# A change to a kernel

A Trainium2 kernel in Tile. Each change is traced through the code before it is run; then its result is given, and at the end why.

## The inputs

From the reference program:

~~~python
D_MODEL = 1024
BATCH = 1
SEQ = 512
DEPTH = 1
PLE_DIM = 256
D_FF = 2816
N_HEADS = 8
N_KV_HEADS = 2
HEAD_DIM = 64
HEADS_PER_GROUP = N_HEADS // N_KV_HEADS
NSA_WIDTH = N_HEADS * HEAD_DIM
KV_WIDTH = N_KV_HEADS * HEAD_DIM
S5_WIDTH = D_MODEL - NSA_WIDTH
S5_GROUP = 16
S5_GROUPS = S5_WIDTH // S5_GROUP
S5_STATE = 64
CMP_LEN = 32
CMP_STRIDE = 16
CMP_HIDDEN = 256
SEL_BLOCK = 64
SEL_TOPK = 16
WINDOW = 512
Q_BLOCK = 128
ROPE_THETA = 10000.0
RMS_EPS = 1e-6
NEG = -1e30
BIG = 1e9
IN_COLS = NSA_WIDTH + 6 * KV_WIDTH + 3 * N_HEADS + S5_WIDTH
kernel_name = "hybrid_nsa_s5_macaron_block"
~~~

The reference program's inputs, by name, type and shape:

~~~text
x: float32 [1, 512, 1024]
p: float32 [1, 1, 512, 256]
norm_ffn1: float32 [1, 1024]
ffn1_w1: float32 [1, 1024, 2816]
ffn1_w3: float32 [1, 1024, 2816]
ffn1_w2: float32 [1, 2816, 1024]
norm_mix: float32 [1, 1024]
w_in: float32 [1, 1024, 1816]
cmp_pe_k: float32 [1, 32, 64]
cmp_pe_v: float32 [1, 32, 64]
cmp_wk1: float32 [1, 2048, 256]
cmp_wk2: float32 [1, 256, 64]
cmp_wv1: float32 [1, 2048, 256]
cmp_wv2: float32 [1, 256, 64]
s5_a_re: float32 [1, 32, 64]
s5_a_im: float32 [1, 32, 64]
s5_log_dt: float32 [1, 32]
s5_b_re: float32 [1, 32, 64, 16]
s5_b_im: float32 [1, 32, 64, 16]
s5_c_re: float32 [1, 32, 16, 64]
s5_c_im: float32 [1, 32, 16, 64]
s5_d: float32 [1, 32, 16]
s5_w_glu: float32 [1, 512, 512]
s5_b_glu: float32 [1, 512]
w_out: float32 [1, 1024, 1024]
norm_ffn2: float32 [1, 1024]
ffn2_w1: float32 [1, 1024, 2816]
ffn2_w3: float32 [1, 1024, 2816]
ffn2_w2: float32 [1, 2816, 1024]
norm_ple: float32 [1, 1024]
w_ple_gate: float32 [1, 1024, 1024]
w_ple: float32 [1, 256, 1024]
norm_final: float32 [1024]
~~~

## The kernel

This version passes the check below. Parts that the changes do not touch are left out, as marked.

~~~python
import math
from contextlib import ExitStack
import numpy as np
import concourse.bass as bass
import concourse.tile as tile
from concourse import mybir
from concourse._compat import with_exitstack
F32 = mybir.dt.float32
FR = mybir.dt.float32r
BF = mybir.dt.bfloat16
I32 = mybir.dt.int32
AF = mybir.ActivationFunctionType
OP = mybir.AluOpType
AX = mybir.AxisListType
D_MODEL = 1024
SEQ = 512
PLE_DIM = 256
D_FF = 2816
KT = D_MODEL // 128
FT_N = D_FF // 128
CHUNKS = [range(0, 6), range(6, 12), range(12, 17), range(17, 22)]
UNIT = 1024
# ... lines 23 to 25 left out
NG = 32
GC = 4
# ... lines 28 to 38 left out
def _unit_widths():
    w = []
    def ffn():
        for kind, i in FFN_ORDER:
            w.extend([UNIT, UNIT] if kind == "up" else [UNIT] * len(CHUNKS[i]))
# ... lines 44 to 53 left out
UNIT_W = _unit_widths()
UNIT_OFF = np.concatenate([[0], np.cumsum(UNIT_W)]).tolist()
@with_exitstack
def block_kernel(ctx: ExitStack, tc: tile.TileContext, a: dict, out: bass.AP):
    nc = tc.nc
    V, S, G, PE = nc.vector, nc.scalar, nc.gpsimd, nc.tensor
    PS = bass.MemoryType.PSUM
    pers = ctx.enter_context(tc.tile_pool(name="pers", bufs=1))
    ring = ctx.enter_context(tc.tile_pool(name="ring", bufs=1))
    psum = ctx.enter_context(tc.tile_pool(name="psum", bufs=2, space=PS))
    dram = ctx.enter_context(tc.tile_pool(name="dram", bufs=1, space=bass.MemoryType.DRAM))
    def bank(tag, shape=(128, 512), dt=F32):
# ... lines 66 to 77 stand in the diff
    G.memset(ones, 1.0)
# ... lines 79 to 97 stand in the diff
        mm(o, wh, xl, False, False)
        mm(o, wl, xh, False, last)
    xpool = ctx.enter_context(tc.tile_pool(name="xpool", bufs=1))
    npool = ctx.enter_context(tc.tile_pool(name="npool", bufs=1))
    class Norm:
        def __init__(self, gi, split=True):
            self.gi = gi
            self.split = split
            if split:
# ... lines 107 to 158 stand in the diff
                        mm3(z[j], wu[j][0][:, sl], wu[j][1][:, sl], nrm.xh[:, k, :], nrm.xl[:, k, :],
                            k == 0, k == KT - 1)
                if not hasattr(nrm, "rb"):
                    nrm.finish()
                t1 = fp.tile([128, SEQ], F32, tag="t1", name="t1")
                V.tensor_tensor(t1, z[0], nrm.rb, OP.mult)
                S.activation(t1, t1, AF.Silu)
                t3 = fp.tile([128, SEQ], F32, tag="t3", name="t3")
# ... lines 167 to 173 left out
            def down(fl, last):
                n = len(fl)
                cur = None
                for m in range(KT):
                    o = bank("C")
                    for j, f in enumerate(fl):
# ... lines 180 to 182 left out
                        sl = slice(q * 128, (q + 1) * 128)
# ... lines 184 to 187 left out
            for kind, i in FFN_ORDER:
                if kind == "up":
                    up(i)
                    for _ in range(2):
                        if wait is not None and i >= wait:
                            wait = next(bg, None)
                else:
                    down(CHUNKS[i], i == len(CHUNKS) - 1)
    s5d = dram.tile([128, NG, 512], F32, tag="s5d", name="s5d")
# ... lines 197 to 216 stand in the diff
                xc, kk, f, p = (sp.tile([128, w], F32, tag=f"ex{i}", name=f"ex{i}") for i in range(4))
                ii = sp.tile([128, w], I32, tag="exi", name="exi")
                V.tensor_scalar(xc, src, 88.0, -87.0, OP.min, OP.max)
                V.tensor_scalar(kk, xc, LOG2E, MAGIC, OP.mult, OP.add)
# ... lines 221 to 231 left out
            def reduce_pi(x, k, ph, mult):
                V.tensor_scalar(k, ph, 1.0 / (mult * math.pi), MAGIC, OP.mult, OP.add)
                V.tensor_scalar(k, k, -MAGIC, None, OP.add)
                src = ph
                for c in PI:
                    V.scalar_tensor_tensor(x, k, -c * mult, src, OP.mult, OP.add)
                    src = x
# ... lines 239 to 248 left out
            J = 9
            ph, px, kk, z = t32("ph", J), t32("px", J), t32("pk", J), t32("pz", J)
            sn, cs = t32("sn", J), t32("cs", J)
# ... lines 252 to 338 left out
            gt = sp.tile([128, NG, 9, 16], F32, tag="big0", name="gt")
            cp = sp.tile([128, NG, 16], F32, name="cp")
            ct = sp.tile([128, NG, 16], F32, tag="bt", name="ct")
# ... lines 342 to 370 left out
            w1 = sp.tile([128, NG, 32], F32, tag="bx", name="w1")
            V.memset(tc_[:, :, 0:1], 1.0)
            V.memset(ts_[:, :, 0:1], 0.0)
            for j in range(6):
                n = 1 << j
                br = cs[:, 3 + j, :, None].to_broadcast([128, NG, n])
# ... lines 377 to 387 left out
            G.tensor_scalar(ts_, ts_, pos, None, OP.mult)
            nc.gpsimd.dma_start(sd, ts_)
    state = {}
    def feed_next(gi, split=True):
        def done(m):
            if m == 0:
                state["n"] = Norm(gi, split)
            state["n"].feed(m)
# ... lines 396 to 405 stand in the diff
        dump_h()
        return
    nm = state["n"]
    ud = dram.tile([512, 8, 64], F32, tag="ud", name="ud")
    yd = dram.tile([512, 8, 64], F32, tag="yd", name="yd")
    qd = dram.tile([64, 8, SEQ], F32, tag="qd", name="qd")
    kd = dram.tile([64, 4, SEQ], F32, tag="kd", name="kd")
    kcd = dram.tile([64, 2, SEQ], F32, tag="kcd", name="kcd")
    vcd = dram.tile([2, 64, SEQ], F32, tag="vcd", name="vcd")
    def mixer(ctx):
        mp = ctx.enter_context(tc.tile_pool(name="mix", bufs=1, reuse_waits="tile"))
        maskq = mp.tile([128, 128], BF, name="maskq")
        maskk = mp.tile([128, 128], BF, name="maskk")
        cmq = mp.tile([128, 4, 32], BF, name="cmq")
        cmk = mp.tile([32, SEQ], BF, name="cmk")
        for dst, n in ((maskq, "maskq"), (maskk, "maskk"), (cmq, "cmaskq"), (cmk, "cmaskk")):
            G.dma_start(dst, a[n])
        sel = mp.tile([48, 8], F32, name="sel")
# ... lines 424 to 428 left out
        w2 = mp.tile([128, 2, 2, 64], F32, name="w2")
        nc.scalar.dma_start(w2, a["cmp_w2"])
        bglu = mp.tile([128, 4], F32, name="bglu")
        nc.scalar.dma_start(bglu, a["b_glu"])
        KA = mp.tile([128, 4, SEQ], FR, name="KA")
        KB = mp.tile([128, 4, SEQ], FR, name="KB")
        KAc = mp.tile([128, 2, 32], FR, name="KAc")
        KBc = mp.tile([128, 2, 32], FR, name="KBc")
        VL = mp.tile([128, 4, 4, 128], FR, name="VL")
        VLc = mp.tile([32, 2, 128], FR, name="VLc")
        gp1 = mp.tile([128, 4, 24], F32, name="gp1")
        for br in range(2):
            V.tensor_copy(KB[64:112, 2 * br:2 * br + 2, :],
                          orow[:, br + 1:br + 2, None].to_broadcast([48, 2, SEQ]))
        zero = mp.tile([128, 64], F32, name="zero")
        G.memset(zero, 0.0)
        tp = ctx.enter_context(tc.tile_pool(name="tmp", bufs=1, reuse_waits="tile"))
        s5x = ExitStack()
        s5w = s5x.enter_context(tc.tile_pool(name="s5w", bufs=2, reuse_waits="tile"))
        V.tensor_copy(KBc[64:112], orow[:, 0:1, None].to_broadcast([48, 2, 32]))
# ... lines 449 to 463 stand in the diff
            V.tensor_tensor(ut.rearrange("p s c -> p c s"), o.rearrange("p (c s) -> p c s", s=8),
                            nm.rb.rearrange("p (c s) -> p c s", s=8), OP.mult)
            nc.sync.dma_start(ud[128 * m:128 * (m + 1)], ut)
        cosr = mp.tile([128, SEQ], F32, name="cosr")
        sinr = mp.tile([128, SEQ], F32, name="sinr")
        for i, t in enumerate((cosr, sinr)):
            raw = tp.tile([128, SEQ], F32, tag=f"r{i + 1}", name="rope")
            nc.scalar.dma_start(raw, a["rope"][:, i])
            V.tensor_tensor(t, raw, nm.rb, OP.mult)
        u8 = s5w.tile([128, NG, 64], F32, tag="u8", name="u8", bufs=1)
        for hf in range(2):
# ... lines 475 to 482 stand in the diff
            co, si = sc[:, :, 384:448], sc[:, :, 448:512]
            w = bank("C", (128, GC, 64))
            for g in range(GC):
                mm(w[:, g], sc[:, g, 0:128], u8[:, GC * j + g], True, True)
            t1, t2 = (s5w.tile([128, GC, 64], F32, tag=n, name=n) for n in ("t1", "t2"))
            V.tensor_tensor(t1, w, co, OP.mult)
            V.tensor_tensor(t2[64:128], w[0:64], si[0:64], OP.mult)
            V.tensor_tensor(t2[0:64], w[64:128], si[64:128], OP.mult)
            V.tensor_tensor(t1, t1, t2, OP.subtract)
            vv = s5w.tile([128, GC, 64], F32, tag="vv", name="vv")
            for g in range(GC):
                V.tensor_tensor_scan(vv[:, g], r8[:, GC * j + g:GC * j + g + 1].to_broadcast([128, 64]), t1[:, g],
# ... lines 495 to 497 left out
            G.tensor_tensor(x2[0:64], vv[64:128], si[64:128], OP.mult)
            V.tensor_tensor(x1, vv, co, OP.mult)
            xx = s5w.tile([128, GC, 64], F32, tag="xx", name="xx")
            G.memset(xx[:, :, 0:1], 0.0)
            V.tensor_tensor(xx[:, :, 1:64], x1[:, :, 0:63], x2[:, :, 0:63], OP.add)
            return sc, xx
        def s5_out(j, ysb, sc, xx):
            y = bank("D", (128, GC, 64))
# ... lines 506 to 521 stand in the diff
            for j in range(NCH):
                nxt = s5_in(j + 1) if j + 1 < NCH else None
                yield
                if j % 4 == 0:
                    ysb = s5w.tile([128, 16, 64], F32, tag="ysb", name="ysb", bufs=1)
                s5_out(j, ysb, *pend)
                if j % 4 == 3:
                    s5_back(j // 4, ysb)
                pend = nxt
                yield
# ... lines 532 to 545 left out
        def kq():
            yield from rotary(kd)
            for b in range(4):
                kf = mp.tile([128, SEQ], F32, tag="ra", name="kf", bufs=2)
                nc.sync.dma_start(kf[0:64], kd[:, b])
                nc.sync.dma_start(kf[64:128], kd[:, b])
                S.copy(KA[:, b], kf)
                V.tensor_tensor(KB[0:64, b], kf[0:64], KA[0:64, b].bitcast(F32), OP.subtract)
            yield from rotary(qd[:, 0:4])
            yield from rotary(qd[:, 4:8])
        def cmp_kv():
            o = proj()
            ta = mp.tile([128, SEQ], F32, tag="ra", name="ra", bufs=2)
            tb = tp.tile([128, SEQ], F32, tag="rb1", name="rb1")
            V.tensor_tensor(ta, o, cosr, OP.mult)
            V.tensor_tensor(tb[0:64], o[64:128], sinr[64:128], OP.mult)
            V.tensor_tensor(tb[64:128], o[0:64], sinr[0:64], OP.mult)
            V.tensor_tensor(ta[0:64], ta[0:64], tb[0:64], OP.subtract)
            V.tensor_tensor(ta[64:128], ta[64:128], tb[64:128], OP.add)
            for half in range(2):
                nc.sync.dma_start(kcd[32 * half:32 * half + 32].rearrange("r g t -> g r t"),
                                  ta[64 * half:64 * half + 64])
            yield
            o = proj()
            ta = mp.tile([128, SEQ], F32, tag="ra", name="ra", bufs=2)
            V.tensor_tensor(ta, o, nm.rb, OP.mult)
# ... lines 572 to 578 stand in the diff
                for k in range(KT):
                    wt = wv[k // 3]
                    sl = slice((k % 3) * 280, (k % 3) * 280 + 280)
                    xs = slice(b * 128, (b + 1) * 128)
                    mm(ov, nm.xh[:, k, xs], wt[0][:, sl], k == 0, False)
                    mm(ov, nm.xh[:, k, xs], wt[1][:, sl], False, False)
                    mm(ov, nm.xl[:, k, xs], wt[0][:, sl], False, k == KT - 1)
                r1 = nm.ri[:, b:b + 1]
                pv = o[:, 0:256].rearrange("p (r d) -> p r d", r=4)
                S.activation(VL[:, b, :, 0:64], pv, AF.Copy, scale=r1)
                V.scalar_tensor_tensor(VL[:, b, :, 64:128], pv, r1, VL[:, b, :, 0:64].bitcast(F32),
# ... lines 590 to 638 stand in the diff
                o = bank("A")
# ... lines 640 to 651 stand in the diff
                S.copy(hv_, nat)
                V.tensor_tensor(ol[:, 4 + m].rearrange("p (c t) -> p c t", t=8), nat, hv_.bitcast(F32), OP.subtract)
                yield
        def out_half(ks, done=None):
            n = len(ks)
            for m in range(KT):
                o = bank("A")
                for j, k in enumerate(ks):
                    q = (m * n + j) % 8
                    if q == 0:
                        wu = unit()
                    sl = slice(q * 128, (q + 1) * 128)
                    mm3(o, wu[0][:, sl], wu[1][:, sl], oh[:, k], ol[:, k], j == 0, j == n - 1)
                V.tensor_tensor(h[:, m], h[:, m], o, OP.add)
# ... lines 666 to 676 stand in the diff
                nc.sync.dma_start(qf[64:128], qd[:, hs, tq])
                S.activation(QA[:, hs], qf, AF.Copy, scale=0.125)
# ... lines 679 to 686 stand in the diff
                    kv = 2 * (br - 1) + hd // 4
                    s_ = bank("B")[:, :nk]
# ... lines 689 to 724 stand in the diff
            for g in range(2):
                hs = slice(4 * g, 4 * g + 4)
                qa = QA[:, hs].rearrange("p h q -> p (h q)")
                qbv = QB[0:112, hs].rearrange("p h q -> p (h q)")
                po = bank("D")
                blocks = [(0, 0)] + [(br, kb) for kb in range(qb + 1) for br in (1, 2)]
                for i, (br, kb) in enumerate(blocks):
                    st = bank("C")
                    if br == 0:
                        n = 32
                        mm(st[:n], KAc[:, g], qa, True, False)
                        mm(st[:n], KBc[0:112, g], qbv, False, False)
                        mm(st[:n], identb[:n, :n], cmk[:, None, tq].to_broadcast([n, 4, 128]), False, True)
                        vl = VLc[:, g]
                    else:
                        n = 128
                        kv = 2 * (br - 1) + g
                        ks = slice(kb * 128, (kb + 1) * 128)
                        mm(st, KA[:, kv, ks], qa, True, False)
                        mm(st, KB[0:112, kv, ks], qbv, False, kb < qb)
# ... lines 745 to 756 stand in the diff
                    mm(po, vl, eh[:n], i == 0, last)
                    if not i:
                        mm(po[0:64], vl[:, 0:64], el[:n], False, False, skip_group_check=True)
                    yield
                t = ap_.tile([64, 2, 2, 128], F32, tag="pt", name="pt", bufs=1)
                S.copy(t.rearrange("p a b q -> p (a b q)"), po[64:128])
                o2 = ap_.tile([128, 2, 128], F32, tag="o2", name="o2")
# ... lines 764 to 768 left out
        def chain(*gs):
            for g in gs:
                yield from g
        def weave(*gens):
            n = max(c for _, c in gens)
            done = [0] * len(gens)
            for i in range(n):
                for j, (g, c) in enumerate(gens):
                    while done[j] * n < (i + 1) * c:
                        next(g, None)
                        done[j] += 1
        def drain(g):
            for _ in g:
                pass
# ... lines 783 to 809 stand in the diff
    if DEBUG_STOP == "mix":
        dump_h()
        return
    ffn(state["n"], feed_next(3))
    ng = state["n"]
    with tc.tile_pool(name="gate", bufs=2, reuse_waits="tile") as gp:
        pp = gp.tile([128, 2, SEQ], F32, tag="pp", name="pp", bufs=1)
# ... lines 817 to 821 left out
        ple = gp.tile([128, KT, SEQ], F32, tag="ple", name="ple", bufs=1)
        for m in range(KT):
            if m % 4 == 0:
                wu = unit()
            o = bank("B")
            for k in range(2):
                q = (m * 2 + k) % 8
# ... lines 829 to 855 stand in the diff
    units = []
    def add(arr):
        units.append(np.ascontiguousarray(arr, dtype=f32).reshape(-1))
    def up_tile(w, f):
        add(w[:, f * 128:(f + 1) * 128].reshape(KT, 128, 128).transpose(1, 0, 2))
    def m_major(w, ms, ks):
        tiles = [w[k * 128:(k + 1) * 128, m * 128:(m + 1) * 128] for m in ms for k in ks]
        for i in range(0, len(tiles), 8):
            add(np.concatenate(tiles[i:i + 8], axis=1))
    def ffn(w1, w3, w2):
        for kind, i in FFN_ORDER:
            if kind == "up":
                up_tile(w1, i)
                up_tile(w3, i)
            else:
                m_major(w2, range(KT), CHUNKS[i])
# ... lines 872 to 874 left out
    kv = [w_in[:, 512 + 128 * i:640 + 128 * i] for i in range(6)]
    kc, vc, ks, vs, kw, vw = kv
# ... lines 877 to 881 left out
    for half in range(2):
        up_tile(kk[:, :, half].reshape(D_MODEL, 128), 0)
    for pair in range(2):
        for half in range(2):
# ... lines 886 to 920 left out
    sel = (rows[:, None] % 8 == np.arange(8)[None, :]).astype(f32)
# ... lines 922 to 930 left out
    sg = np.ones((128, 2), f32)
# ... lines 932 to 934 left out
    w2 = np.stack([x["cmp_wk2"][0].reshape(2, 128, 64).transpose(1, 0, 2),
                   x["cmp_wv2"][0].reshape(2, 128, 64).transpose(1, 0, 2)], axis=1)
# ... lines 937 to 972 left out
~~~

## The check

Each version is built for the chip and then run in the instruction-level simulator with its race detector on. The run must end, and the outputs must be finite and agree with the reference within bounds. A version can fail by a data race, a semaphore race, a deadlock, NaN or inf, wrong values, a read of memory that it has not written, or a refusal by the build. The simulator fills memory that was never written with NaN and refuses most reads of bytes that still belong to an earlier tile. Tile gives a tile its slot at its first write; tiles of one tag take their slots in the order in which the code first writes them, while other ready work may be reordered; a deadlock over slots is found when the kernel is built.

## Change 1, to the kernel above

~~~diff
--- before.py
+++ after.py
@@ -66,12 +66,24 @@
         return psum.tile(list(shape), dt, tag=tag, name="ps_" + tag)
     h = pers.tile([128, KT, SEQ], F32, name="h")
     xv = a["xT"].rearrange("(k p) t -> p k t", p=128)
-    for k in range(KT):
-        (nc.sync if k % 2 == 0 else nc.scalar).dma_start(h[:, k, :], xv[:, k, :])
     gains = pers.tile([128, 4, KT], F32, name="gains")
     nc.scalar.dma_start(gains, a["gains"])
+    raws, loads = {}, {}
+    def load_unit(i, q):
+        w = UNIT_W[i]
+        raw = ring.tile([128, UNIT], F32, tag="raw", name="raw", bufs=4)
+        src = a["wpack"][128 * UNIT_OFF[i]:128 * UNIT_OFF[i + 1]].rearrange("(p c) -> p c", c=w)
+        loads[i] = q.dma_start(raw[:, :w], src)
+        raws[i] = raw
+    load_unit(0, nc.sync)
+    for k in range(KT):
+        nc.sync.dma_start(h[:, k, :], xv[:, k, :])
+        if k == 5:
+            load_unit(1, nc.sync)
+    load_unit(2, nc.sync)
+    load_unit(3, nc.sync)
     ident = pers.tile([128, 128], F32, name="ident")
-    nc.scalar.dma_start(ident, a["ident"])
+    nc.gpsimd.dma_start(ident, a["ident"])
     identb = pers.tile([128, 128], BF, name="identb")
     G.tensor_copy(identb, ident)
     ones = pers.tile([128, 128], F32, name="ones")
@@ -79,19 +91,21 @@
     def mm(o, lhsT, rhs, start, stop, **kw):
         PE.matmul(o, lhsT, rhs, start=start, stop=stop, **kw)
     unit_i = [0]
-    def unit(raw_only=False):
+    def unit(raw_only=False, keep=None, sub=None):
         i = unit_i[0]
         unit_i[0] += 1
         w = UNIT_W[i]
-        raw = ring.tile([128, UNIT], F32, tag="raw", name="raw", bufs=4)
-        src = a["wpack"][128 * UNIT_OFF[i]:128 * UNIT_OFF[i + 1]].rearrange("(p c) -> p c", c=w)
-        nc.scalar.dma_start(raw[:, :w], src)
+        if i not in raws:
+            load_unit(i, nc.scalar)
+        raw = raws.pop(i)
         if raw_only:
             return raw
-        hi = ring.tile([128, UNIT], FR, tag="hi", name="hi", bufs=3)
-        S.copy(hi[:, :w], raw[:, :w])
-        lo = ring.tile([128, UNIT], FR, tag="lo", name="lo", bufs=3)
-        V.tensor_tensor(lo[:, :w], raw[:, :w], hi[:, :w].bitcast(F32), OP.subtract)
+        pool, n = (keep, 5) if keep else (ring, 3)
+        hi = pool.tile([128, UNIT], FR, tag="hi", name="hi", bufs=n)
+        lo = pool.tile([128, UNIT], FR, tag="lo", name="lo", bufs=n)
+        for c in ((slice(0, 512), slice(512, w)) if i == 0 else (slice(0, w),)):
+            S.copy(hi[:, c], raw[:, c])
+            (sub or V).tensor_tensor(lo[:, c], raw[:, c], hi[:, c].bitcast(F32), OP.subtract)
         return hi, lo
     def mm3(o, wh, wl, xh, xl, first, last):
         mm(o, wh, xh, first, False)
@@ -107,52 +121,55 @@
                 self.xh = xpool.tile([128, KT, SEQ], FR, tag="xh", name="xh")
                 self.xl = xpool.tile([128, KT, SEQ], FR, tag="xl", name="xl")
             self.acc = npool.tile([128, SEQ], F32, tag="acc", name="acc", bufs=1)
-        def feed(self, k):
-            hk = h[:, k, :]
-            if self.split:
-                g = gains[:, self.gi, k:k + 1]
-                S.activation(self.xh[:, k, :], hk, AF.Copy, scale=g)
-                V.scalar_tensor_tensor(self.xl[:, k, :], hk, g, self.xh[:, k, :].bitcast(F32),
-                                       OP.mult, OP.subtract)
+        def split_k(self, k):
+            g = gains[:, self.gi, k:k + 1]
+            S.activation(self.xh[:, k, :], h[:, k, :], AF.Copy, scale=g)
+            V.scalar_tensor_tensor(self.xl[:, k, :], h[:, k, :], g, self.xh[:, k, :].bitcast(F32),
+                                   OP.mult, OP.subtract)
+        def square(self, k, adder):
             if k == 0:
-                S.activation(self.acc, hk, AF.Square)
+                S.activation(self.acc, h[:, k, :], AF.Square)
             else:
                 sq = npool.tile([128, SEQ], F32, tag="sq", name="sq", bufs=1)
-                S.activation(sq, hk, AF.Square)
-                V.tensor_tensor(self.acc, self.acc, sq, OP.add)
+                S.activation(sq, h[:, k, :], AF.Square)
+                adder.tensor_tensor(self.acc, self.acc, sq, OP.add)
+        def feed(self, k):
+            if self.split:
+                self.split_k(k)
+            self.square(k, V)
         def finish(self):
-            st = bank("D", (128, 4))
-            for b in range(4):
-                mm(st[:, b:b + 1], self.acc[:, b * 128:(b + 1) * 128], ones[:, 0:1], True, True)
-            ms = npool.tile([128, 4], F32, tag="ms", name="ms", bufs=2)
-            V.tensor_scalar(ms, st, 1.0 / D_MODEL, 1e-6, OP.mult, OP.add)
-            ri = npool.tile([128, 4], F32, tag="ri", name="ri", bufs=2)
-            G.tensor_tensor(ri, ms, negh, OP.pow)
-            t = npool.tile([128, 4], F32, tag="nt", name="nt", bufs=2)
-            V.tensor_tensor(t, ri, ri, OP.mult)
-            V.tensor_tensor(t, t, ms, OP.mult)
-            V.tensor_scalar(t, t, -0.5, 1.5, OP.mult, OP.add)
-            V.tensor_tensor(ri, ri, t, OP.mult)
-            dg = npool.tile([128, 4, 128], F32, tag="dg", name="dg")
-            for b in range(4):
-                V.tensor_scalar(dg[:, b, :], ident, ri[:, b:b + 1], None, OP.mult)
-            pb = bank("D")
-            mm(pb, ones, dg.rearrange("p b t -> p (b t)"), True, True)
-            rb = npool.tile([128, SEQ], F32, tag="rb", name="rb", bufs=1)
-            V.tensor_copy(rb, pb)
-            self.ri, self.rb = ri, rb
+            self.ri, pb = rsqrt_rows([self.acc], 4)
+            self.rb = npool.tile([128, SEQ], F32, tag="rb", name="rb", bufs=1)
+            V.tensor_copy(self.rb, pb)
+    def rsqrt_rows(parts, nb):
+        st = bank("D", (128, 4))[:, :nb]
+        for b in range(nb):
+            for i, t in enumerate(parts):
+                mm(st[:, b:b + 1], t[:, b * 128:(b + 1) * 128], ones[:, 0:1], i == 0, i == len(parts) - 1)
+        ms, ri, t = (npool.tile([128, 4], F32, tag=n, name=n, bufs=2)[:, :nb] for n in ("ms", "ri", "nt"))
+        V.tensor_scalar(ms, st, 1.0 / D_MODEL, 1e-6, OP.mult, OP.add)
+        G.tensor_tensor(ri, ms, negh[:, :nb], OP.pow)
+        V.tensor_tensor(t, ri, ri, OP.mult)
+        V.scalar_tensor_tensor(t, t, -0.5, ms, OP.mult, OP.mult)
+        V.scalar_tensor_tensor(ri, t, 1.5, ri, OP.add, OP.mult)
+        dg = npool.tile([128, 4, 128], F32, tag="dg", name="dg")[:, :nb]
+        for b in range(nb):
+            V.tensor_scalar(dg[:, b, :], ident, ri[:, b:b + 1], None, OP.mult)
+        pb = bank("D")[:, :nb * 128]
+        mm(pb, ones, dg.rearrange("p b t -> p (b t)"), True, True)
+        return ri, pb
     def dump_h():
         for k in range(KT):
             nc.sync.dma_start(out.rearrange("(k p) t -> p k t", p=128)[:, k, :], h[:, k, :])
     negh = pers.tile([128, 4], F32, name="negh")
     G.memset(negh, -0.5)
-    def ffn(nrm, done, bg=None):
+    def ffn(nrm, done, bg=None, first=None):
         wait = next(bg) if bg else None
         with tc.tile_pool(name="ffn", bufs=2, reuse_waits="tile") as fp:
             hid = {}
             def up(f):
-                wu = [unit(), unit()]
-                z = [bank("A"), bank("B")]
+                wu = [first if f == 0 and first else unit(), unit()]
+                z = [bank("C"), bank("C")] if f == 2 else [bank("A"), bank("B")]
                 for j in range(2):
                     for k in range(KT):
                         sl = slice(k * 128, (k + 1) * 128)
@@ -197,20 +214,23 @@
     fd, md, gd, cd, sd = (s5d[:, :, i:j] for i, j in ((0, 128), (128, 256), (256, 384), (384, 448), (448, 512)))
     r8 = pers.tile([128, NG], F32, name="r8")
     def s5_constants(sp):
-        yield 1
+        yield 3
         if True:
             def t32(name, n=1):
                 return sp.tile([128, n, NG], F32, name=name) if n > 1 else sp.tile([128, NG], F32, name=name)
+            def late(dst, src):
+                with tc.issue_after(loads[7].ins):
+                    nc.scalar.dma_start(dst, src)
             prm = t32("prm", 3)
-            nc.scalar.dma_start(prm, a["s5_prm"])
+            late(prm, a["s5_prm"])
             bx = sp.tile([128, 2, NG, 16], F32, tag="bx", name="bx")
-            nc.scalar.dma_start(bx, a["s5_b"])
+            late(bx, a["s5_b"])
             cx = sp.tile([128, 2, NG, 16], F32, name="cx")
-            nc.scalar.dma_start(cx, a["s5_c"])
+            late(cx, a["s5_c"])
             dk = sp.tile([16, NG], F32, name="dk")
-            nc.scalar.dma_start(dk, a["s5_dT"])
+            late(dk, a["s5_dT"])
             sgn = sp.tile([128, 2], F32, name="sgn")
-            nc.scalar.dma_start(sgn, a["sgn"])
+            late(sgn, a["sgn"])
             are, aim, ldt = prm[:, 0], prm[:, 1], prm[:, 2]
             neg, pos = sgn[:, 0:1], sgn[:, 1:2]
             def exp(dst, src, w):
@@ -396,10 +416,13 @@
         return done
     n1 = Norm(0)
     for k in range(KT):
-        n1.feed(k)
+        n1.split_k(k)
+    first = unit()
+    for k in range(KT):
+        n1.square(k, G)
     with tc.tile_pool(name="s5c", bufs=1, reuse_waits="tile") as sp:
         bg = s5_constants(sp)
-        ffn(n1, feed_next(1), bg)
+        ffn(n1, feed_next(1), bg, first)
         for _ in bg:
             pass
     if DEBUG_STOP == "ffn1":
@@ -449,15 +472,27 @@
         V.tensor_copy(VLc.rearrange("p g d -> p (g d)"), zero[:32, 0:1].to_broadcast([32, 256]))
         V.tensor_copy(KAc.rearrange("p g d -> p (g d)"), zero)
         V.tensor_copy(KBc[0:64].rearrange("p g d -> p (g d)"), zero[0:64])
-        def proj(extra=None):
-            wu = unit()
-            o = bank("A")
+        def proj(tag="A"):
+            wu = unit(sub=G)
+            o = bank(tag)
             for k in range(KT):
                 sl = slice(k * 128, (k + 1) * 128)
                 mm3(o, wu[0][:, sl], wu[1][:, sl], nm.xh[:, k, :], nm.xl[:, k, :], k == 0, k == KT - 1)
             return o
+        run = {}
+        def act(*args, **kw):
+            if "after" in run:
+                with tc.issue_after(run["after"].ins):
+                    run["last"] = S.activation(*args, **kw)
+            else:
+                run["last"] = S.activation(*args, **kw)
+        def new_run(table=None):
+            if "last" in run:
+                run["after"] = run["last"]
+            if table:
+                run["after"] = tc.keep_in_program_order(S.preload_act_table_set(table))
         for m in range(4):
-            o = proj()
+            o = proj("AB"[m % 2])
             if m == 0:
                 nm.finish()
             ut = mp.tile([128, 8, 64], F32, tag="ut", name="ut", bufs=2)
@@ -475,8 +510,6 @@
             for s_ in range(8):
                 nc.sync.dma_start(u8[16 * s_:16 * s_ + 16, 16 * hf:16 * hf + 16],
                                   ud[256 * hf:256 * hf + 256, s_].rearrange("(g i) c -> i g c", i=16))
-        yh = mp.tile([128, 4, 8, 64], FR, tag="yh", name="yh")
-        yl = mp.tile([128, 4, 8, 64], FR, tag="yl", name="yl")
         def s5_in(j):
             sc = s5w.tile([128, GC, 512], F32, tag="sc", name="sc", bufs=3)
             G.dma_start(sc, s5d[:, GC * j:GC * j + GC])
@@ -506,16 +539,11 @@
             for g in range(GC):
                 mm(y[:, g], sc[:, g, 128:256], u8[:, GC * j + g], True, False)
                 mm(y[:, g], sc[:, g, 256:384], xx[:, g], False, True)
-            S.activation(ysb[:, (GC * j) % 16:(GC * j) % 16 + GC], y, AF.Gelu_apprx_tanh)
+            S.copy(ysb[:, (GC * j) % 16:(GC * j) % 16 + GC], y)
         def s5_back(hf, ysb):
             for t in range(8):
                 nc.sync.dma_start(yd[256 * hf:256 * hf + 256, t].rearrange("(g o) c -> o g c", o=16),
                                   ysb[16 * t:16 * t + 16])
-            for m in (2 * hf, 2 * hf + 1):
-                yt = mp.tile([128, 8, 64], F32, tag="ut", name="yt", bufs=2)
-                nc.sync.dma_start(yt, yd[128 * m:128 * m + 128])
-                S.copy(yh[:, m], yt)
-                V.tensor_tensor(yl[:, m], yt, yh[:, m].bitcast(F32), OP.subtract)
         def s5_all():
             pend = s5_in(0)
             yield
@@ -572,7 +600,7 @@
             nc.sync.dma_start(vcd.rearrange("g d t -> (g d) t"), ta)
             yield
         def v_gates():
-            wv = [unit(), unit(), unit()]
+            wv = [unit(sub=G) for _ in range(3)]
             for b in range(4):
                 o = bank("A")
                 ov = o[:, :280]
@@ -590,49 +618,67 @@
                                        OP.mult, OP.subtract)
                 V.tensor_scalar(gp1[:, b], o[:, 256:280], r1, -1.0, OP.mult, OP.mult)
                 yield
-            S.activation(gp1, gp1, AF.Exp)
+            act(gp1, gp1, AF.Exp)
             V.tensor_scalar(gp1, gp1, 5e35, 1.0, OP.min, OP.add)
-        def compress(src, i, hid):
-            st = ap_.tile([128, 2, SEQ], F32, tag="cst", name="cst", bufs=1)
-            nc.sync.dma_start(st[0:64], src)
-            nc.sync.dma_start(st[64:128, :, 0:SEQ - 1], src[:, :, 1:SEQ])
+        def compress(src, i, pss):
+            ev = []
+            for g in range(2):
+                st = tp.tile([128, SEQ], F32, tag=f"r{g + 1}", name="cst")
+                nc.sync.dma_start(st[0:64], src[:, g])
+                nc.sync.dma_start(st[64:128, 0:SEQ - 1], src[:, g, 1:SEQ])
+                ev.append(st.rearrange("p (j l r) -> p l j r", l=8, r=2)[:, :, :, 0])
             sp = []
-            ev = st.rearrange("p g (j l r) -> p l g j r", l=8, r=2)[:, :, :, :, 0]
             for half in range(2):
-                t = ap_.tile([128, 8, 2, 32], F32, tag=f"cs{half}", name="cs", bufs=1)
+                t = tp.tile([128, SEQ], F32, tag=("rb1", "r3")[half], name="cs")
+                t = t.rearrange("p (l g j) -> p l g j", l=8, g=2)
                 for g in range(2):
-                    G.tensor_tensor(t[:, :, g], ev[:, :, g],
+                    G.tensor_tensor(t[:, :, g], ev[g],
                                     pe[:, i, 8 * half:8 * half + 8, None].to_broadcast([128, 8, 32]), OP.add)
                 sp.append(t)
-            ps = [bank("D", (128, 2, 31)) for _ in range(2)]
+            ps = bank("D", (63, 256))
             for q in range(4):
                 raw = unit(True)
                 for lq in range(4):
                     l = 4 * q + lq
                     lo = l // 8
-                    rhs = sp[lo][:, l % 8, :, lo:lo + 31]
-                    for m in range(2):
-                        mm(ps[m], raw[:, lq * 256 + m * 128:lq * 256 + m * 128 + 128], rhs, l == 0, l == 15)
+                    xs = sp[lo][:, l % 8].rearrange("p g j -> p (g j)")[:, lo:lo + 63]
+                    mm(ps, xs, raw[:, lq * 256:lq * 256 + 256], l == 0, l == 15)
                 yield
+            pss.append(ps)
+        def cmp_all():
+            hkv = npool.tile([128, SEQ], F32, tag="acc", name="chid", bufs=1)[:, :252]
+            hk, hv = hkv.rearrange("p (i m c) -> i p m c", i=2, m=2)[0], hkv.rearrange("p (i m c) -> i p m c", i=2, m=2)[1]
+            pss = []
+            yield from compress(kcd, 0, pss)
+            yield from compress(vcd.rearrange("g d t -> d g t"), 1, pss)
+            for ps, hid in zip(pss, (hk, hv)):
+                ht = mp.tile([128, SEQ], F32, tag="ra", name="ht", bufs=2)[:63, :256]
+                act(ht, ps, AF.Gelu_apprx_tanh)
+                pt = bank("C", (128, 2, 63))
+                for m in range(2):
+                    mm(pt[:, m], ht[:, m * 128:m * 128 + 128], ident[:63, :63], True, True)
+                S.copy(hid, pt)
+            p = bank("D", (64, 2, 32))
             for m in range(2):
-                S.activation(hid[:, m], ps[m].rearrange("p g j -> p (g j)"), AF.Gelu_apprx_tanh)
-        def cmp_all():
-            hk, hv = (mp.tile([128, 2, 62], F32, name=f"chid{i}") for i in range(2))
-            yield from compress(kcd, 0, hk)
-            yield from compress(vcd.rearrange("g d t -> d g t"), 1, hv)
-            p = bank("D", (64, 2, 31))
-            for m in range(2):
-                mm(p, w2[:, 0, m], hk[:, m], m == 0, m == 1)
+                mm(p.rearrange("p g j -> p (g j)")[:, 0:63], w2[:, 0, m], hk[:, m], m == 0, m == 1)
+            p = p[:, :, 0:31]
             S.copy(KAc[0:64, :, 0:31], p)
             S.copy(KAc[64:128, :, 0:31], p)
             V.tensor_tensor(KBc[0:64, :, 0:31], p, KAc[0:64, :, 0:31].bitcast(F32), OP.subtract)
             for g in range(2):
                 p = bank("D", (31, 64))
                 for m in range(2):
-                    mm(p, hv[:, m, 31 * g:31 * g + 31], w2[:, 1, m], m == 0, m == 1)
+                    mm(p, hv[:, m, 32 * g:32 * g + 31], w2[:, 1, m], m == 0, m == 1)
                 S.copy(VLc[0:31, g, 0:64], p)
                 V.tensor_tensor(VLc[0:31, g, 64:128], p, VLc[0:31, g, 0:64].bitcast(F32), OP.subtract)
         def glu():
+            for m in range(4):
+                yt = mp.tile([128, SEQ], F32, tag="ut", name="yt", bufs=2)
+                nc.sync.dma_start(yt, yd[128 * m:128 * m + 128].rearrange("p t c -> p (t c)"))
+                act(yt, yt, AF.Gelu_apprx_tanh)
+                S.copy(oh[:, m], yt)
+                V.tensor_tensor(ol[:, m], yt, oh[:, m].bitcast(F32), OP.subtract)
+            yield
             for m in range(4):
                 if m % 2 == 0:
                     wu = unit()
@@ -640,12 +686,11 @@
                 for k in range(4):
                     q = (m * 4 + k) % 8
                     sl = slice(q * 128, (q + 1) * 128)
-                    mm3(o, wu[0][:, sl], wu[1][:, sl], yh[:, k].rearrange("p t c -> p (t c)"),
-                        yl[:, k].rearrange("p t c -> p (t c)"), k == 0, k == 3)
+                    mm3(o, wu[0][:, sl], wu[1][:, sl], oh[:, k], ol[:, k], k == 0, k == 3)
                 sg = mp.tile([128, 8, 64], F32, tag="ut", name="sg", bufs=2)
-                S.activation(sg.rearrange("p t c -> p (t c)"), o, AF.Sigmoid, bias=bglu[:, m:m + 1])
+                act(sg.rearrange("p t c -> p (t c)"), o, AF.Sigmoid, bias=bglu[:, m:m + 1])
                 yf = mp.tile([128, 8, 64], F32, tag="ra", name="yf", bufs=2)
-                G.tensor_tensor(yf, yh[:, m].bitcast(F32), yl[:, m].bitcast(F32), OP.add)
+                G.tensor_tensor(yf.rearrange("p t c -> p (t c)"), oh[:, m].bitcast(F32), ol[:, m].bitcast(F32), OP.add)
                 V.tensor_tensor(sg, sg, yf, OP.mult)
                 nat = sg.rearrange("p t c -> p c t")
                 hv_ = oh[:, 4 + m].rearrange("p (c t) -> p c t", t=8)
@@ -666,11 +711,13 @@
                 if done:
                     done(m)
                 yield
-        def scores(qb, env):
+        nmax = mp.tile([128, 4, 3, 8], F32, name="nmax")
+        den = mp.tile([128, 4, 3, 8], F32, name="den")
+        def scores(qb, env, pool):
             nk = (qb + 1) * 128
             tq = slice(qb * 128, (qb + 1) * 128)
-            QA = ap_.tile([128, 8, 128], FR, tag="QA", name="QA")
-            QB = ap_.tile([128, 8, 128], FR, tag="QB", name="QB")
+            QA = pool.tile([128, 8, 128], FR, tag="QA", name="QA", bufs=2)
+            QB = pool.tile([128, 8, 128], FR, tag="QB", name="QB", bufs=2)
             for hs in (slice(0, 4), slice(4, 8)):
                 qf = mp.tile([128, 4, 128], F32, tag="ra", name="qf", bufs=2)
                 nc.sync.dma_start(qf[0:64], qd[:, hs, tq])
@@ -679,8 +726,6 @@
                 V.tensor_scalar(QB[0:64, hs], qf[0:64], 0.125, None, OP.mult)
                 V.scalar_tensor_tensor(QA[64:128, hs], qf[64:128], 0.125, QA[64:128, hs].bitcast(F32),
                                        OP.mult, OP.subtract)
-            nm_ = ap_.tile([128, 3, 8], F32, tag="mx", name="nmax")
-            den = ap_.tile([128, 3, 8], F32, tag="den", name="den")
             env.update(QA=QA, QB=QB)
             for br in (1, 2):
                 for hd in range(8):
@@ -689,36 +734,43 @@
                     mm(s_, QA[:, hd], KA[:, kv, :nk], True, False)
                     mm(s_, QB[0:64, hd], KB[0:64, kv, :nk], False, False)
                     mm(s_[:, nk - 128:], identb, maskq, False, True)
-                    mc = nm_[:, br, hd:hd + 1]
+                    mc = nmax[:, qb, br, hd:hd + 1]
                     V.tensor_reduce(mc, s_, AX.X, OP.max, negate=True)
-                    junk = ap_.tile([128, SEQ], BF, tag="junk", name="junk", bufs=1)
-                    S.activation(junk[:, :nk], s_, AF.Exp, bias=mc, accum_out=den[:, br, hd:hd + 1])
+                    junk = npool.tile([128, SEQ], F32, tag="sq", name="junk", bufs=1)
+                    act(junk[:, :nk], s_, AF.Exp, bias=mc, accum_out=den[:, qb, br, hd:hd + 1])
                     yield
-            sc = bank("B", (128, 8, 32))
-            for hd in range(8):
-                g = hd // 4
-                mm(sc[:, hd], QA[:, hd], KAc[:, g], True, False)
-                mm(sc[:, hd], QB[0:64, hd], KBc[0:64, g], False, False)
-                mm(sc[:, hd], identb, cmq[:, qb], False, True)
-            V.tensor_reduce(nm_[:, 0], sc, AX.X, OP.max, negate=True)
-            V.tensor_scalar(nm_[:, 0], nm_[:, 0], 1e25, None, OP.min)
-            ec = ap_.tile([128, 8, 32], F32, tag="ec", name="ec", bufs=1)
-            V.tensor_tensor(ec, sc, nm_[:, 0, :, None].to_broadcast([128, 8, 32]), OP.add)
-            S.activation(ec, ec, AF.Exp)
-            V.tensor_reduce(den[:, 0], ec, AX.X, OP.add)
-            V.tensor_scalar(den[:, 0], den[:, 0], 1e-30, None, OP.max)
-            lw = ap_.tile([128, 24], F32, tag="lw", name="lw")
-            V.tensor_tensor(lw, den.rearrange("p b h -> p (b h)"), gp1[:, qb], OP.mult)
-            S.activation(lw, lw, AF.Ln)
-            V.tensor_tensor(lw, nm_.rearrange("p b h -> p (b h)"), lw, OP.subtract)
-            cc = ap_.tile([128, 2, 24], FR, tag="cc", name="cc")
-            V.tensor_copy(cc[:, 0], lw)
-            V.tensor_tensor(cc[:, 1], lw, cc[:, 0].bitcast(F32), OP.subtract)
-            ct = bank("D", (48, 128))
-            mm(ct, cc.rearrange("p a b -> p (a b)").bitcast(F32), ident, True, True)
-            V.tensor_tensor(QB[64:112], ct[:, None, :].to_broadcast([48, 8, 128]),
-                            sel[:, :, None].to_broadcast([48, 8, 128]), OP.mult)
-            yield
+        def shifts():
+            for qb in range(4):
+                QA, QB = envs[qb]["QA"], envs[qb]["QB"]
+                sc = bank("B", (128, 8, 32))
+                for hd in range(8):
+                    g = hd // 4
+                    mm(sc[:, hd], QA[:, hd], KAc[:, g], True, False)
+                    mm(sc[:, hd], QB[0:64, hd], KBc[0:64, g], False, False)
+                    mm(sc[:, hd], identb, cmq[:, qb], False, True)
+                mc = nmax[:, qb, 0]
+                V.tensor_reduce(mc, sc, AX.X, OP.max, negate=True)
+                V.tensor_scalar(mc, mc, 1e25, None, OP.min)
+                ec = npool.tile([128, 4, 128], F32, tag="dg", name="ec").rearrange("p b t -> p (b t)")[:, :256]
+                ec = ec.rearrange("p (h c) -> p h c", h=8)
+                V.tensor_tensor(ec, sc, mc[:, :, None].to_broadcast([128, 8, 32]), OP.add)
+                act(ec, ec, AF.Exp)
+                V.tensor_reduce(den[:, qb, 0], ec, AX.X, OP.add)
+            V.tensor_scalar(den[:, :, 0], den[:, :, 0], 1e-30, None, OP.max)
+            new_run()
+            lw = mp.tile([128, SEQ], F32, tag="ra", name="lw", bufs=2)[:, :96]
+            V.tensor_tensor(lw, den.rearrange("p q b h -> p (q b h)"), gp1.rearrange("p q c -> p (q c)"), OP.mult)
+            act(lw, lw, AF.Ln)
+            V.tensor_tensor(lw, nmax.rearrange("p q b h -> p (q b h)"), lw, OP.subtract)
+            cc = mp.tile([128, SEQ], FR, tag="ra", name="cc", bufs=2)[:, :192].rearrange("p (q a c) -> p q a c", q=4, a=2)
+            lw = lw.rearrange("p (q c) -> p q c", q=4)
+            V.tensor_copy(cc[:, :, 0], lw)
+            V.tensor_tensor(cc[:, :, 1], lw, cc[:, :, 0].bitcast(F32), OP.subtract)
+            for qb in (3, 2, 1, 0):
+                ct = bank("D", (48, 128))
+                mm(ct, cc[:, qb].rearrange("p a b -> p (a b)").bitcast(F32), ident, True, True)
+                V.tensor_tensor(envs[qb]["QB"][64:112], ct[:, None, :].to_broadcast([48, 8, 128]),
+                                sel[:, :, None].to_broadcast([48, 8, 128]), OP.mult)
         def values(qb, env):
             tq = slice(qb * 128, (qb + 1) * 128)
             QA, QB = env["QA"], env["QB"]
@@ -745,12 +797,12 @@
                         if kb == qb:
                             mm(st, identb, maskk[:, None, :].to_broadcast([128, 4, 128]), False, True)
                         vl = VL[:, kb, kv]
-                    e = ap_.tile([128, 512], F32, tag="e", name="e", bufs=2)
-                    eh = ap_.tile([128, 512], FR, tag="eh", name="eh", bufs=2)
-                    S.activation(e[:n], st[:n], AF.Exp)
+                    e = ap_.tile([128, 512], F32, tag="e", name="e", bufs=3)
+                    eh = ap_.tile([128, 512], FR, tag="eh", name="eh", bufs=3)
+                    act(e[:n], st[:n], AF.Exp)
                     V.tensor_copy(eh[:n], e[:n])
-                    el = ap_.tile([128, 512], FR, tag="el", name="el", bufs=2)
-                    G.tensor_tensor(el[:n], e[:n], eh[:n].bitcast(F32), OP.subtract)
+                    el = ap_.tile([128, 512], FR, tag="el", name="el", bufs=3)
+                    (V if i % 2 else G).tensor_tensor(el[:n], e[:n], eh[:n].bitcast(F32), OP.subtract)
                     last = i == len(blocks) - 1
                     if i:
                         mm(po[0:64], vl[:, 0:64], el[:n], False, False, skip_group_check=True)
@@ -783,27 +835,30 @@
         oh = xpool.tile([128, KT, SEQ], FR, tag="xh", name="oh")
         ol = xpool.tile([128, KT, SEQ], FR, tag="xl", name="ol")
         envs = {qb: {} for qb in range(4)}
-        s5g, kqg = s5_all(), kq()
-        weave((s5g, 17), (kqg, 6))
+        s5g, pg = s5_all(), chain(cmp_kv(), v_gates())
+        sg = chain(scores(3, envs[3], mp), scores(2, envs[2], mp))
+        weave((s5g, 9), (kq(), 6))
+        new_run("exp_and_others")
+        weave((s5g, 8), (pg, 6), (sg, 32))
         drain(s5g)
-        drain(kqg)
+        drain(pg)
+        drain(sg)
         s5x.close()
         ap_ = ctx.enter_context(tc.tile_pool(name="att", bufs=2, reuse_waits="tile"))
-        sg = scores(3, envs[3])
-        rest = chain(cmp_kv(), v_gates(), cmp_all())
-        weave((rest, 14), (sg, 16))
-        drain(rest)
+        sg = chain(scores(1, envs[1], ap_), scores(0, envs[0], ap_))
+        cg, gg = cmp_all(), glu()
+        weave((sg, 32), (cg, 8))
         drain(sg)
-        fill = chain(glu(), out_half(range(4, 8)))
-        for qb, nf in ((3, 5), (2, 3), (1, 2)):
-            sg, vg = scores(qb - 1, envs[qb - 1]), values(qb, envs[qb])
-            weave((vg, 2 * (2 * qb + 3)), (sg, 17), (fill, nf))
-            drain(sg)
-            drain(vg)
-        vg = values(0, envs[0])
-        weave((vg, 6), (fill, 1))
-        drain(vg)
-        drain(fill)
+        new_run()
+        drain(cg)
+        next(gg)
+        new_run("exp_and_others")
+        shifts()
+        new_run()
+        drain(gg)
+        new_run("exp_and_others")
+        fill = out_half(range(4, 8))
+        weave((chain(*(values(qb, envs[qb]) for qb in (3, 2, 1, 0))), 48), (fill, 8))
         drain(out_half(range(4), feed_next(2)))
     with ExitStack() as mctx:
         mixer(mctx)
@@ -829,27 +884,43 @@
                 sl = slice(q * 128, (q + 1) * 128)
                 mm3(o, wu[0][:, sl], wu[1][:, sl], ph[:, k], pl[:, k], k == 0, k == 1)
             S.copy(ple[:, m], o)
-        nf = Norm(0, False)
         gf = gp.tile([128, KT], F32, tag="gf", name="gf", bufs=1)
         nc.scalar.dma_start(gf, a["gain_f"])
-        for m in range(KT):
-            wu = unit()
-            o = bank("A")
-            for k in range(KT):
-                sl = slice(k * 128, (k + 1) * 128)
-                mm3(o, wu[0][:, sl], wu[1][:, sl], ng.xh[:, k], ng.xl[:, k], k == 0, k == KT - 1)
-            if m == 0:
-                ng.finish()
-            t = gp.tile([128, SEQ], F32, tag="gt", name="gt")
-            V.tensor_tensor(t, o, ng.rb, OP.mult)
-            S.activation(t, t, AF.Sigmoid)
-            V.tensor_tensor(t, t, ple[:, m], OP.mult)
-            V.tensor_tensor(h[:, m, :], h[:, m, :], t, OP.add)
-            nf.feed(m)
-        nf.finish()
-        for m in range(KT):
-            V.scalar_tensor_tensor(ple[:, m], h[:, m], gf[:, m:m + 1], nf.rb, OP.mult, OP.mult)
-            (nc.sync if m % 2 else nc.scalar).dma_start(out.rearrange("(k p) t -> p k t", p=128)[:, m, :], ple[:, m])
+        acc = npool.tile([128, SEQ], F32, tag="acc", name="accf", bufs=1)
+        ov = out.rearrange("(k p) t -> p k t", p=128)
+        HS = SEQ // 2
+        gate_w = []
+        for hf in range(2):
+            cs = slice(hf * HS, hf * HS + HS)
+            for i in range(KT):
+                m = i if hf == 0 else KT - 1 - i
+                if hf == 0:
+                    gate_w.append(unit(keep=gp if m < KT - 3 else None))
+                wu = gate_w[m]
+                o = bank("AB"[i % 2])[:, :HS]
+                for k in range(KT):
+                    sl = slice(k * 128, (k + 1) * 128)
+                    mm3(o, wu[0][:, sl], wu[1][:, sl], ng.xh[:, k, cs], ng.xl[:, k, cs], k == 0, k == KT - 1)
+                if i == 0 and hf == 0:
+                    ng.finish()
+                t = gp.tile([128, HS], F32, tag="gt", name="gt")
+                V.tensor_tensor(t, o, ng.rb[:, cs], OP.mult)
+                S.activation(t, t, AF.Sigmoid)
+                V.tensor_tensor(t, t, ple[:, m, cs], OP.mult)
+                V.tensor_tensor(h[:, m, cs], h[:, m, cs], t, OP.add)
+                if i == 0:
+                    S.activation(acc[:, cs], h[:, m, cs], AF.Square)
+                else:
+                    sq = gp.tile([128, HS], F32, tag="gsq", name="gsq")
+                    S.activation(sq, h[:, m, cs], AF.Square)
+                    if i < KT - 1:
+                        V.tensor_tensor(acc[:, cs], acc[:, cs], sq, OP.add)
+            _, pb = rsqrt_rows([acc[:, cs], sq], 2)
+            for m in range(KT):
+                eng = G if m % 4 == 3 else V
+                eng.scalar_tensor_tensor(ple[:, m, cs], h[:, m, cs], gf[:, m:m + 1], pb, OP.mult, OP.mult)
+                if m % 2:
+                    nc.sync.dma_start(ov[:, m - 1:m + 1, cs], ple[:, m - 1:m + 1, cs])
 DEBUG_STOP = None
 def _pack_weights(x):
     f32 = np.float32
~~~

### Trace

1. Hunks in order.
 - Loads: `h` moves to the sync queue; `load_unit` fills `raw` (4 slots); `ident` moves to the GpSimd queue.
 - `unit`: gains `keep` and `sub`; unit 0 is split in two pieces.
 - `Norm`: split into `split_k`, `square` and `rsqrt_rows`, with the row statistics and the broadcast in bank tag D.
 - `ffn`: gains `first`; `z` uses tag C for f == 2.
 - S5 constants: start at yield 3, with parameter loads issued after `loads[7]`.
 - Mixer: `proj(tag)`, `act`, `new_run`; GELU moves from `s5_out` to `glu`; `yh`/`yl` become `oh`/`ol`.
 - Compression: operands are swapped, with PSUM shape (63, 256) and `chid` in tag `acc`.
 - Scores: `nmax`/`den` become persistent over qb; `shifts` is new; `e`/`eh`/`el` get 3 buffers, and `el` alternates V and G.
 - Schedule: rewoven.
 - Gate: column halves, kept weights, `rsqrt_rows` with 2 parts, a V/G split of the final product, and paired stores.

2. Raw slots. `load_unit(0..3)` writes four tiles of `raw`, bufs 4. Unit 4 calls `load_unit(i, nc.scalar)` and takes slot 0 after unit 0's `S.copy` and subtract have read it. Those reads are emitted by `first = unit()`, before unit 4 is traced. `raws.pop(i)` hands out each tile once. No cycle arises.

3. Is `loads[7]` present when `late` runs? `wait = next(bg)` returns 3 and resumes only once `i >= wait` after `up(i)`. By `up(3)` the units traced are at least 0 to 7, two for each of f = 0..3, if ups come in index order. `FFN_ORDER` is left out; CHUNKS[0] needs f 0..5, so a down cannot come sensibly before then. The key exists on that reading.

4. `first`: `up(0)` uses `first if f == 0 and first else unit()`, then `unit()` for the second. Unit 0 is consumed once, so the index order holds. The two pieces 0:512 and 512:1024 cover `hi` and `lo` fully before matmuls read them.

5. `square(k, G)` adds `self.acc` and `sq`, both SBUF tiles from `npool`: legal on GpSimd. `sub=G` subtracts `raw` and `hi`, both SBUF: legal.

6. `rsqrt_rows` arithmetic. Before: t = ri·ri·ms, then -0.5t + 1.5, then ri·t. After: t = ri², t = (t·-0.5)·ms, ri = (t + 1.5)·ri. These are equal. The `pow` on G reads `ms` and `negh`, both SBUF; `ms` was read out of `st` by V. With two parts, column b starts with `i == 0` and adds at i == 1. Column b + 1 opens only after column b is complete, so the start flag's clearing of the bank's bits harms no open group.

7. PSUM slots. A, B, C and D with two buffers each make eight banks. For f == 2 `z` takes both C banks; `down` uses C at other times. In `cmp_all` the two `ps` tiles hold both D banks until `ht` is formed; the transpose `pt` uses C. The next D tile `p` follows the last `act(ht, ps, ...)`. The woven `scores` uses B only, and the S5 part that used D has been drained. No cycle.

8. Compression indices. `xs` takes columns lo to lo + 63 of 64, so lo = 1 ends at 64. Output row 31 crosses from g = 0 to g = 1 and is dropped by `p[:, :, 0:31]`, and by `32 * g:32 * g + 31`, which ends at 63 for g = 1. `st[64:128, 511]` is not loaded, but `ev` keeps r = 0, whose highest index is 510. No unwritten byte is read.

9. `den` and `nmax`: branches 1 and 2 are written per qb and head in `scores`, branch 0 for all four qb in `shifts`, before `lw` reads all 96 columns. `gp1` is complete after `drain(pg)`. `QB[64:112]` is written by `shifts` before any `values` runs. `QA`/`QB` for qb 3 and 2 fill the two slots in `mp`, those for 1 and 0 the two in `att`; all four stay live.

10. `glu` now writes `oh[:, m]` from `yd`, and `out_half(range(4), ...)` needs those entries to be replaced by attention output. The `values` lines that write them are left out, but the glu matmuls are traced by `drain(gg)` before `values`, so the tile dependency orders the overwrite. `yd` is written by `s5_back` before.

11. Gate weights. For m = 0..4 `keep=gp` gives 5 slots in `hi` and `lo`; m = 5, 6, 7 use ring's 3. The second half traverses m from 7 to 0 with no new unit, so nothing must be evicted. `sq` after the loop is the tile of i == 7, and `acc` holds i = 0..6: the two parts sum to the whole.

12. The final product. `_, pb = rsqrt_rows([acc[:, cs], sq], 2)`. Inside, `pb = bank("D")[:, :nb * 128]`, and `bank` returns `psum.tile(...)` from a pool with `space=PS`. So `pb` is a PSUM view of shape [128, 256], and here nothing copies it to SBUF: `Norm.finish` does `V.tensor_copy(self.rb, pb)`, while the gate code does not.

13. Running the loop: m = 0, 1, 2 give `eng = V`, whose operands are `h`, the pointer scalar `gf` and one PSUM tensor `pb`; that is legal, with one PSUM tensor input. At m = 3, `m % 4 == 3`, so `eng = G` and the instruction is `G.scalar_tensor_tensor(ple[:, 3, cs], h[:, 3, cs], gf[:, 3:4], pb, OP.mult, OP.mult)`. Its second tensor input is `pb`, in PSUM. m = 7 repeats it, and the second half repeats both.

14. Could this be allowed in some form? The engine is named explicitly, so nothing reroutes it. The Trainium skill's PSUM page states that GpSimd has neither PSUM read nor write ports and that any GpSimd instruction with a PSUM operand fails the compiler's verifier. The GPSIMD page repeats that the engine has no PSUM access. The operand is illegal on every schedule.

15. Other G uses, for comparison: `G.tensor_tensor(yf...)` reads `oh`/`ol`; the `el` subtraction reads `e` and `eh`; the compress add reads `ev` and `pe`. `ev`, `e`, `eh`, `oh` and `ol` are SBUF tiles; the definition of `pe` is left out. Only the gate product hands G a printed PSUM tile.

16. Weighing. Slots, indices and the rewoven order turned up no fault in the printed lines; the table preload `S.preload_act_table_set` and some hidden lines stay unverified. The GpSimd read of `pb` is certain and is met while the kernel is built, ahead of any run. The forecast is that the build refuses the kernel at the `eng.scalar_tensor_tensor` with m = 3.

Verdict before the run: the build refuses it (chance of passing: 3 in 100).

### Result

The version was refused by the build.

~~~text
ValueError: I-8498: Engine Pool is invalid for TensorScalarPtr instruction. Must be DVE. A scalar_tensor_tensor runs only on the Vector engine (DVE), and the compiler refuses the program. Use nc.vector.scalar_tensor_tensor
  line 1041, in kernel: block_kernel(tc, aps, out)
  line 921, in block_kernel: eng.scalar_tensor_tensor(ple[:, m, cs], h[:, m, cs], gf[:, m:m + 1], pb, OP.mult, OP.mult)
~~~

## Trying a fix

The message refuses `eng.scalar_tensor_tensor(...)` because a TensorScalarPtr instruction may run only on DVE, not on Pool. In the gate loop `eng = G if m % 4 == 3 else V` selects `G` first at m = 3, so the fourth product of the first half is refused. Steps 13 and 14 found this call but blamed only its PSUM operand `pb`. Both objections stand: an SBUF copy of `pb` alone would leave the opcode on Pool. A repair that keeps the V/G split must give GpSimd an allowed opcode and SBUF operands. `S.activation` can form `pb * gf` in a `gt` tile, and `G.tensor_tensor` can multiply it by `h`. This keeps the split of the final products, which sending all of them to `V` would drop. No other printed line gives GpSimd this opcode.

~~~diff
--- before.py
+++ after.py
@@ -918,6 +918,10 @@
             _, pb = rsqrt_rows([acc[:, cs], sq], 2)
             for m in range(KT):
-                eng = G if m % 4 == 3 else V
-                eng.scalar_tensor_tensor(ple[:, m, cs], h[:, m, cs], gf[:, m:m + 1], pb, OP.mult, OP.mult)
+                if m % 4 == 3:
+                    t = gp.tile([128, HS], F32, tag="gt", name="gt")
+                    S.activation(t, pb, AF.Copy, scale=gf[:, m:m + 1])
+                    G.tensor_tensor(ple[:, m, cs], h[:, m, cs], t, OP.mult)
+                else:
+                    V.scalar_tensor_tensor(ple[:, m, cs], h[:, m, cs], gf[:, m:m + 1], pb, OP.mult, OP.mult)
                 if m % 2:
                     nc.sync.dma_start(ov[:, m - 1:m + 1, cs], ple[:, m - 1:m + 1, cs])
~~~

ScalarE reads `pb` from PSUM with a per-partition scale, as the `VL` activation already does, and GpSimd then multiplies two SBUF operands. The `gt` tag keeps its shape and two slots, so no space is added, and each product is still written before its paired store. The main risk lies in what the refusal hid: slot allocation, ordering across the rewoven mixer, and races are only now tested. Those unseen checks keep the chance well below certainty. Chance of passing: 77 in 100.

The patched version gave wrong values.

~~~text
output 0 (1, 512, 1024): relative error 3.319e-01 (under 2e-2 is asked for); farthest at (0, 46, 559): -1.0488430261611938 for 2.1527976989746094
~~~

### A second try, on top of the first

The first refusal is gone, and a fault that it hid now shows. `values` yields once per block: 2 * (9 + 7 + 5 + 3) = 48 times over the four query blocks. `weave` calls `next` exactly 48 times on the chain and stops at the last yield of qb 0, g = 1. The `po` evacuation after that yield is never traced, so its attention output is missing and `oh`/`ol` likely keep the GLU input there. Row 46 of the farthest element lies in qb 0. The change dropped `drain(vg)`. A repair must run the chain to its end before `out_half(range(4), ...)` reads it. `kq()` also lost its drain; whether work follows its sixth yield rests on the left-out `rotary`, so it gets one too. `out_half` has nothing after its last yield.

~~~diff
--- before.py
+++ after.py
@@ -838,5 +838,7 @@
         s5g, pg = s5_all(), chain(cmp_kv(), v_gates())
         sg = chain(scores(3, envs[3], mp), scores(2, envs[2], mp))
-        weave((s5g, 9), (kq(), 6))
+        kqg = kq()
+        weave((s5g, 9), (kqg, 6))
+        drain(kqg)
         new_run("exp_and_others")
         weave((s5g, 8), (pg, 6), (sg, 32))
@@ -859,5 +861,7 @@
         new_run("exp_and_others")
         fill = out_half(range(4, 8))
-        weave((chain(*(values(qb, envs[qb]) for qb in (3, 2, 1, 0))), 48), (fill, 8))
+        vg = chain(*(values(qb, envs[qb]) for qb in (3, 2, 1, 0)))
+        weave((vg, 48), (fill, 8))
+        drain(vg)
         drain(out_half(range(4), feed_next(2)))
     with ExitStack() as mctx:
~~~

Draining `vg` traces the last `S.copy(t..., po[64:128])` and the lines after it, so the missing group should reach `oh` and `ol` before the closing `out_half` reads them. Draining `kqg` completes rotary work or does nothing, and the weight units keep their order. The build, the run and the race detector already accepted the rest, and the added instructions repeat those of earlier groups. A second source of wrong values could still hide behind the large error. Chance of passing: 90 in 100.

The patched version passed the check.

The run confirms that both faults are gone for the check; the patched version was not run on a chip. The patch cures them and keeps the V/G split, at the price of a ScalarE pass at m = 3 and m = 7 of each half. That `kq()` had work left is a guess at `rotary`, and the stale `oh`/`ol` rest on unprinted lines of `values`.

## Why change 1 failed

Two rules decide the case. The first comes from the builder's message: a `scalar_tensor_tensor` exists only on the Vector engine, whatever memory its operands lie in. Before the change the product was issued as `V.scalar_tensor_tensor` with `nf.rb`, an SBUF copy. The Trainium skill's PSUM page separately forbids GpSimd the operand `pb`, a view of a PSUM bank; that it alone would have been refused is not run.

The second rule is Python's: code after a generator's last `yield` is executed only by one more `next`. A `weave` whose count equals the number of yields therefore leaves that tail out, and instructions that are never traced are ordered or awaited by nothing. Before the change each `weave` over `values` was followed by `drain(vg)`, and the one over `kq()` by `drain(kqg)`. The finite output shows that a missing tail need not give NaN.

On a chip. The build refuses this version, so no program exists and nothing reaches a chip.

The trace in hindsight. The forecast of a refusal was right, and the failing call and m = 3 were the right place. The outcome was reached by a different cause: steps 13, 14 and 16 rest on the operand `pb` in PSUM, whereas the builder refused the instruction on Pool whatever its operands. The PSUM rule quoted in step 14 holds by the skill page; it is not what stopped this build.

Step 16 also says that the rewoven order turned up no fault. The wrong values of the first try show one. Step 10 asked only whether the overwrite of `oh` by `values` is ordered after the glu matmuls; it did not ask whether `values` is traced to its end.

Step 3 rested on the unprinted `FFN_ORDER`. The patched version keeps the loads issued after `loads[7]` and `S.preload_act_table_set`, and it passed, so neither that doubt nor the table preload left open in step 16 was a fault for the check.

To carry over. When a change hands an existing instruction to another engine, by name or through a variable such as `eng`, check first that the instruction exists on that engine, then that the engine can reach each operand's memory. When a change reweaves generators, count the yields against the calls of `next`, and see that every generator with code after its last yield is run to its end, by a drain or by one more `next`, before its results are read.
